# A change to a kernel

A Trainium2 kernel in Tile for eight cores. Each change is traced through the code before it is run; then its result is given, and at the end why.

## The inputs

From the reference program:

~~~python
D_MODEL = 1024
BATCH = 1
SEQ = 2048
DEPTH = 1
D_CONV = 512
CONV_K = 3
N_HEADS = 8
HEAD_DIM = 64
D_ATTN = N_HEADS * HEAD_DIM
N_IDX_HEADS = 8
IDX_DIM = 64
TOPK_MAX = 256
Q_BLOCK = 128
N_BUCKETS = 32
MAX_EXACT = 16
MAX_DISTANCE = 128
D_FF = -(-8 * D_MODEL // (3 * 256)) * 256
EPS = 1e-6
PROJ_SIZES = (
    D_CONV, D_CONV, D_CONV,
    D_ATTN, HEAD_DIM, HEAD_DIM,
    N_IDX_HEADS * IDX_DIM, IDX_DIM,
    N_IDX_HEADS,
    D_MODEL, D_MODEL,
)
N_PROJ = int(sum(PROJ_SIZES))
PROJ_SPLITS = [int(v) for v in np.cumsum(PROJ_SIZES)[:-1]]
kernel_name = "hybrid_shortconv_dsa_gated_block"
_drawn_inputs = setup_float32
def setup_float32(seed: int = 0) -> dict:
    key = jax.random.key(0)
    ks = jax.random.split(key, 16)
    f32 = jnp.float32
    nrm = lambda k, shape, scale: jax.random.normal(k, shape, f32) * scale
    return {
        "x": nrm(ks[0], (BATCH, SEQ, D_MODEL), 1.0),
        "g_mix": 1.0 + nrm(ks[1], (DEPTH, D_MODEL), 0.02),
        "w_in": nrm(ks[2], (DEPTH, D_MODEL, N_PROJ), D_MODEL ** -0.5),
        "b_gate": nrm(ks[3], (DEPTH, 2 * D_MODEL), 0.02),
        "conv_w": nrm(ks[4], (DEPTH, CONV_K, D_CONV), CONV_K ** -0.5),
        "w_branch_a": nrm(ks[5], (DEPTH, D_CONV, D_MODEL), D_CONV ** -0.5),
        "w_branch_b": nrm(ks[6], (DEPTH, D_ATTN, D_MODEL), D_ATTN ** -0.5),
        "w_out": nrm(ks[7], (DEPTH, D_MODEL, D_MODEL), D_MODEL ** -0.5),
        "rel_bias": nrm(ks[8], (N_BUCKETS, N_HEADS), 0.5),
        "g_ffn": 1.0 + nrm(ks[9], (DEPTH, D_MODEL), 0.02),
        "w_ffn_gate": nrm(ks[10], (DEPTH, D_MODEL, D_FF), D_MODEL ** -0.5),
        "w_ffn_up": nrm(ks[11], (DEPTH, D_MODEL, D_FF), D_MODEL ** -0.5),
        "w_ffn_down": nrm(ks[12], (DEPTH, D_FF, D_MODEL), D_FF ** -0.5),
        "g_final": 1.0 + nrm(ks[13], (D_MODEL,), 0.02),
    }
def setup_float32(seed=0):
    import zlib
    import numpy as np
    out = dict(_drawn_inputs(seed))
    spreads = {}
    factors = {'b_gate': 8.0, 'rel_bias': 3.096, 'g_ffn': 4.255, 'g_final': 2.743}
    for name, (base, spread) in spreads.items():
        noise = np.random.default_rng([zlib.crc32(name.encode()), seed]).standard_normal(out[name].shape)
        drawn = base * np.exp(spread * noise) if base else spread * noise
        out[name] = __import__('jax').numpy.asarray(drawn.astype(out[name].dtype))
    for name, factor in factors.items():
        out[name] = (out[name] * factor).astype(out[name].dtype)
    return out
def setup_inputs():
    return {k: jnp.asarray(v).astype(jnp.bfloat16) for k, v in setup_float32(0).items()}
~~~

## The kernel

This version passes the check below. Lines that stand in the diff are not repeated here, as marked.

~~~python
import math
import numpy as np
import ml_dtypes
import concourse.bass as bass
from concourse import mybir
BF = mybir.dt.bfloat16
F32 = mybir.dt.float32
F16 = mybir.dt.float16
ALU = mybir.AluOpType
AF = mybir.ActivationFunctionType
AX = mybir.AxisListType
S, D, H, DFF, TOPK = 2048, 1024, 8, 2816, 256
NFB = DFF // 128
EPS = 1e-6
BIG = 1e30
N_ITER = 10
GROUPS = [list(range(8))]
def input_shard_spec():
    return {}
def _bucket(n):
    n = np.maximum(n, 0)
    with np.errstate(divide="ignore"):
        large = 16 + (
            np.log(np.maximum(n, 1).astype(np.float32) / np.float32(16))
            / np.float32(math.log(8.0))
            * np.float32(16)
        ).astype(np.int32)
    return np.where(n < 16, n, np.minimum(large, 31))
def _tables():
    u = np.arange(-124, 260)
    oh = np.zeros((4, 32, u.size), np.float32)
    for i in range(4):
        bk = _bucket(i + 128 - u)
        oh[i] = bk[None, :] == np.arange(32)[:, None]
    oh = oh.reshape(128, u.size).astype(ml_dtypes.bfloat16)
    t = np.arange(S)
    n = (t + 1).astype(np.float64)
    big = n > TOPK
    k = np.where(big, TOPK, 1)
    tok = np.zeros((S, 8), np.float32)
    ncols = np.where(t < 1024, 1024.0, 2048.0)
    tok[:, 0] = ncols / n
    tok[:, 1] = np.sqrt((k - 1) / (n - k + 1)) * 1.001 + 1e-3
    tok[:, 2] = np.sqrt((n - k) / k) * 1.001 + 1e-3
    tok[:, 3] = np.where(big, 3e38, -1e20)
    tok[:, 4] = np.where(big, 1e-30, 1e6)
    tok[:, 5] = (t >= 2).astype(np.float32)
    pad = np.zeros((1, 15 * 128), np.float32)
    pad[:, : 7 * 128] = -BIG
    tri = np.where(np.arange(128)[None, :] > np.arange(128)[:, None], -BIG, 0.0)
    return oh, tok, pad.astype(ml_dtypes.bfloat16), tri.astype(ml_dtypes.bfloat16)
def kernel(tc, ins, outs):
    nc = tc.nc
    V, A, G, PE, SP = nc.vector, nc.scalar, nc.gpsimd, nc.tensor, nc.sync
    out = outs[0]
    x = ins["x"][0]
    w_in = ins["w_in"][0].rearrange("(c p) n -> p c n", p=128)
    wa_d = ins["w_branch_a"][0].rearrange("(c p) n -> p c n", p=128)
    wb_d = ins["w_branch_b"][0].rearrange("(c p) n -> p c n", p=128)
    wo_d = ins["w_out"][0].rearrange("(c p) n -> p c n", p=128)
    wg_d = ins["w_ffn_gate"][0].rearrange("(c p) n -> p c n", p=128)
    wu_d = ins["w_ffn_up"][0].rearrange("(c p) n -> p c n", p=128)
    wd_d = ins["w_ffn_down"][0].rearrange("(c p) n -> p c n", p=128)
    oh_np, tok_np, pad_np, tri_np = _tables()
    oh_d = nc.inline_tensor(oh_np, name="oh_tab")
    tok_d = nc.inline_tensor(tok_np, name="tok_tab")
    pad_d = nc.inline_tensor(pad_np, name="pad_tab")
    tri_d = nc.inline_tensor(tri_np, name="tri_tab")
    id_d = nc.inline_tensor(np.eye(128, dtype=np.float32).astype(ml_dtypes.bfloat16), name="id_tab")
    pid = nc.partition_id()
    from contextlib import ExitStack
    with ExitStack() as st:
        const = st.enter_context(tc.sbuf_pool(name="const", bufs=1))
        wp = st.enter_context(tc.sbuf_pool(name="wp", bufs=7))
        big = st.enter_context(tc.psum_pool(name="big", bufs=2))
        acc = st.enter_context(tc.psum_pool(name="acc", bufs=4))
        dram = st.enter_context(tc.tile_pool(name="dram", bufs=1, space=bass.MemoryType.DRAM))
        def cst(shape, dt, name):
            return const.tile(shape, dt, name=name)
        def pacc(shape=(128, 512), dt=F32):
# ... lines 81 to 86 stand in the diff
        gmix = cst([128, D], BF, "gmix")
# ... lines 88 to 133 stand in the diff
            ss = cst([128, 1], F32, f"ss{tag}")
            rs = cst([128, 1], F32, f"rs{tag}")
            A.activation(junk[:p, :], src, AF.Square, accum_out=ss[:p, :])
            V.tensor_scalar(ss[:p, :], ss[:p, :], 1.0 / D, EPS, ALU.mult, ALU.add)
            G.tensor_tensor(rs[:p, :], ss[:p, :], mhalf[:p, :], ALU.pow)
            V.scalar_tensor_tensor(dst, src, rs[:p, :], gb[:p, :], ALU.mult, ALU.mult)
        hs = [cst([128, D], BF, f"h{s}") for s in range(2)]
        hh = cst([4, D], BF, "hh")
        hT = cst([128, 8, 260], BF, "hT")
        hTv = hT[:].rearrange("p c (s t) -> p c s t", s=2)
        for s in range(2):
            rms(xs[s][:], gmix, hs[s][:], 128, f"m{s}")
            tp = pacc([128, 8, 128], BF)
            for c in range(8):
                PE.transpose(tp[:, c, :], hs[s][:, 128 * c : 128 * c + 128], ident[:])
            A.copy(hTv[:, :, s, 2:130], tp[:])
        rms(xh[:], gmix, hh[:], 4, "mh")
        tp = pacc([128, 8, 4], BF)
        for c in range(8):
            PE.transpose(tp[:, c, :], hh[:, 128 * c : 128 * c + 128], ident[0:4, 0:4])
        V.tensor_copy(hTv[:, :, :, 0:2], tp[:].rearrange("p c (s t) -> p c s t", s=2))
        def mm_cols(ps, wt, lo, n, halo=False):
            for c in range(8):
                PE.matmul(ps, wt[:, c, lo : lo + n], hT[:, c, :] if halo else hTv[:, c, :, 2:130], start=c == 0, stop=c == 7)
        mine = at([64, 3, 256], BF, "mine")
        every = at([64, 8, 3, 256], BF, "every", tag="T0")
        for i, lo in ((1, 640), (0, 0), (2, 64)):
            ps = pacc([64, 256])
            mm_cols(ps[:], w_kvi, lo, 64)
            (A.copy if i == 1 else V.tensor_copy)(mine[:, i, :], ps[:])
        cc_cm = tc.collective(replica_groups=GROUPS, shared_outs=[every[:]], sems=1)
        cc = cc_cm.__enter__()
        inc = cc.remote_dma_broadcast_einops(
            every[:].rearrange("p r i t -> p r (i t)"), mine[:].rearrange("p i t -> p (i t)"),
            remote_sem=cc.sems[0], repeat="R p f -> S p R f")
# ... lines 169 to 175 stand in the diff
            V.tensor_copy(iqT[:, b, :], ps[:])
        diag = at([128, 2, 8, 128], BF, "diag")
        iwt = at([128, 2, 8], F32, "iwt")
        for s in range(2):
            ps = pacc([128, 8])
            for c in range(8):
                PE.matmul(ps[:], hTv[:, c, s, 2:130], w_kvi[:, c, 704:712], start=c == 0, stop=c == 7)
# ... lines 183 to 287 stand in the diff
                    else:
                        V.tensor_scalar(r[:].rearrange("p a b -> p (a b)"), d[:], 0.0, None, ALU.max)
                    if g == ng - 1:
                        G.affine_select(r[:, :, 384:512], r[:, :, 384:512], pattern=[[0, 2], [-1, 128]], compare_op=ALU.is_ge, fill=0.0, base=0, channel_multiplier=1)
                    rts.append(r)
                for hp in range(4):
# ... lines 294 to 303 stand in the diff
            V.tensor_scalar(e2[:], e2[:], tk[:, 0:1], None, ALU.mult)
            V.tensor_tensor(sd[:], mu[:], mu[:], ALU.mult)
            V.tensor_tensor(e2[:], e2[:], sd[:], ALU.subtract)
            V.tensor_scalar(e2[:], e2[:], 0.0, None, ALU.max)
            G.tensor_tensor(sd[:], e2[:], phalf[:], ALU.pow)
            V.tensor_scalar(lo[:], sd[:], tk[:, 1:2], -1.0, ALU.mult, ALU.mult)
            V.tensor_tensor(lo[:], lo[:], mu[:], ALU.add)
            V.tensor_scalar(wd[:], tk[:, 1:2], tk[:, 2:3], None, ALU.add)
# ... lines 312 to 329 stand in the diff
                    V.tensor_scalar(dd[:], cnts[:, i : i + 1], float(TOPK), 0.5, ALU.is_ge, ALU.subtract)
                    V.scalar_tensor_tensor(y[:], dd[:], 2.0 ** -(i + 1), y[:], ALU.mult, ALU.add)
# ... lines 332 to 337 stand in the diff
                    A.activation(j8[:], s32[:], AF.Sign, bias=y[:], accum_out=cnts[:, i : i + 1])
                    V.tensor_scalar(dd[:], cnts[:, i : i + 1], float(2 * TOPK - W), 0.5, ALU.is_ge, ALU.subtract)
                    V.scalar_tensor_tensor(y[:], dd[:], -(2.0 ** -(i + 1)), y[:], ALU.mult, ALU.add)
                V.tensor_scalar(hi_[:], y[:], -1.0, 2.0 ** -(N_ITER + 1), ALU.mult, ALU.add)
                V.tensor_scalar(cnts[:], cnts[:], 0.5, float(W // 2), ALU.mult, ALU.add)
                cmp_src = s32
            c2 = small(f"c2{s}", N_ITER)
            chi = small(f"chi{s}")
            V.scalar_tensor_tensor(c2[:], cnts[:], float(TOPK), cnts[:], ALU.is_lt, ALU.mult)
            V.tensor_reduce(chi[:], c2[:], AX.X, ALU.max)
            V.tensor_scalar(chi[:], chi[:], -1.0, float(TOPK - 1), ALU.mult, ALU.add)
            V.tensor_scalar(chi[:], chi[:], 7.0, None, ALU.min)
            vm = at([128, W], F32, f"vm{s}", tag=("T5", "T0")[s])
            v8 = small(f"v8{s}", 8)
            V.scalar_tensor_tensor(vm[:], cmp_src[:], hi_[:], s32[:], ALU.is_lt, ALU.mult)
            V.max(v8[:], vm[:])
            V.scalar_tensor_tensor(v8[:], iota8[:], chi[:], v8[:], ALU.is_ge, ALU.mult)
            thr = small(f"thr{s}")
            V.tensor_reduce(thr[:], v8[:], AX.X, ALU.max)
            V.tensor_tensor(thr[:], thr[:], tk[:, 3:4], ALU.min)
            sel = at([128, W], BF, f"sel{s}", tag=("T7", "TL0")[s])
            V.tensor_scalar(sel[:], s32[:], thr[:], None, ALU.is_ge)
            mT = at([128, W // 128, 128], BF, f"mT{s}", tag=("T8", "T4")[s])
            for q in range(W // 1024):
# ... lines 362 to 386 stand in the diff
            o = [pacc([128, 4, 65]) for _ in range(2)]
            for c in range(nch):
                near = nch - 1 - c
                L = pbig()
                for par in range(2):
                    Lp = L[:, 512 * par : 512 * par + 512]
# ... lines 393 to 399 stand in the diff
                A.activation(p[:].rearrange("p h t -> p (h t)"), L[:], AF.Exp)
                V.tensor_tensor(pm[:], p[:], selT[s][:, c, None, :].broadcast_to([128, 8, 128]), ALU.mult)
                for par in range(2):
                    for hp in range(4):
                        PE.matmul(o[par][:, hp, :], pm[:, 4 * par + hp, :], vw[:, c, :], start=c == 0 and hp == 0, stop=c == nch - 1, skip_group_check=True)
            rec = at([128, 2, 4], F32, f"rec{s}")
            on = at([128, 4, 2, 64], BF, f"on{s}")
            for par in range(2):
                V.reciprocal(rec[:, par, :], o[par][:, :, 64])
                V.tensor_tensor(on[:, :, par, :], o[par][:, :, 0:64], rec[:, par, :, None].broadcast_to([128, 4, 64]), ALU.mult)
            ps = pacc([128, 4, 128], BF)
# ... lines 411 to 442 stand in the diff
            wg = wload(wg_d[:, :, 512 * q : 512 * q + n], 8, n)
            wu = wload(wu_d[:, :, 512 * q : 512 * q + n], 8, n)
            for b in range(0, n // 128, 2):
                pg, pu = pacc([128, 2, 256]), pacc([128, 2, 256])
                for w, p in ((wg, pg), (wu, pu)):
                    for e in range(2):
                        for c in range(8):
                            PE.matmul(p[:, e, :], w[:, c, 128 * (b + e) : 128 * (b + e) + 128], h2T[:, c].rearrange("p s t -> p (s t)"), start=c == 0, stop=c == 7)
                f = 4 * q + b
                sg = ffp.tile([128, 2, 256], F32, name="sg", tag="sg", bufs=2)
# ... lines 453 to 459 stand in the diff
                for f in range(NFB):
                    PE.matmul(ps[:, 512 * n : 512 * n + 512], ff[:, f, 128 * s : 128 * s + 128], wds[f // 4][:, f % 4, 512 * n : 512 * n + 512], start=f == 0, stop=f == NFB - 1)
            x2 = ffp.tile([128, D], F32, name=f"x2{s}")
            o = ffp.tile([128, D], BF, name=f"o{s}")
# ... lines 464 to 469 stand in the diff
~~~

## The check

Each version is built for the chip and then run in the instruction-level simulator with its race detector on. The run must end, and the outputs must be finite and agree with the reference within bounds. A version can fail by a data race, a semaphore race, a deadlock, NaN or inf, wrong values, a read of memory that it has not written, or a refusal by the build. The simulator fills memory that was never written with NaN and refuses most reads of bytes that still belong to an earlier tile. Tile gives a tile its slot at its first write; tiles of one tag take their slots in the order in which the code first writes them, while other ready work may be reordered; a deadlock over slots is found when the kernel is built.

## Change 1, to the kernel above

~~~diff
--- before.py
+++ after.py
@@ -81,6 +81,14 @@
             return acc.tile(list(shape), dt, name="acc", tag="acc")
         def pbig():
             return big.tile([128, 1024], F32, name="big", tag="big")
+        att_cm = tc.sbuf_pool(name="att", bufs=1)
+        att = att_cm.__enter__()
+        def at(shape, dt, name, **kw):
+            return att.tile(shape, dt, name=name, **kw)
+        def wload(src, c, n):
+            t = wp.tile([128, c, n], BF, name="w", tag="w")
+            SP.dma_start(out=t[:], in_=src)
+            return t
         xs = [cst([128, D], BF, f"x{s}") for s in range(2)]
         xh = cst([4, D], BF, "xh")
         ident = cst([128, 128], BF, "ident")
@@ -88,46 +96,45 @@
         gffn = cst([128, D], BF, "gffn")
         gfin = cst([128, D], BF, "gfin")
         tok = [cst([128, 8], F32, f"tok{s}") for s in range(2)]
-        for s in range(2):
-            SP.dma_start(out=xs[s][:], in_=x[bass.ds(pid * 128 + 1024 * s, 128), :])
-        A.dma_start(out=xh[0:2, :], in_=x[bass.ds((pid * 128 + 2046) % 2048, 2), :])
-        A.dma_start(out=xh[2:4, :], in_=x[bass.ds(pid * 128 + 1022, 2), :])
-        A.dma_start(out=gmix[:], in_=ins["g_mix"][0].partition_broadcast(128))
-        A.dma_start(out=ident[:], in_=id_d[:, :])
-        for s in range(2):
-            A.dma_start(out=tok[s][:], in_=tok_d[bass.ds(pid * 128 + 1024 * s, 128), :])
-        def wload(src, c, n):
-            t = wp.tile([128, c, n], BF, name="w", tag="w")
-            SP.dma_start(out=t[:], in_=src)
-            return t
-        att_cm = tc.sbuf_pool(name="att", bufs=1)
-        att = att_cm.__enter__()
-        def at(shape, dt, name, **kw):
-            return att.tile(shape, dt, name=name, **kw)
-        w_kvi = at([128, 8, 712], BF, "w_kvi", tag="T6")
-        SP.dma_start(out=w_kvi[:], in_=w_in[:, :, 2048:2760])
-        w_q = wload(w_in[:, :, 1536:2048], 8, 512)
         padrow = cst([1, 1024], BF, "padrow")
         ones1 = cst([1, 128], BF, "ones1")
         tri = cst([128, 128], BF, "tri")
+        ohs = at([128, oh_np.shape[1]], BF, "ohs")
+        rel4 = cst([128, 8], BF, "rel4")
+        r31 = cst([128, 8], BF, "r31")
+        prow = cst([28, 128], BF, "prow")
+        mhalf = cst([128, 1], F32, "mhalf")
+        phalf = cst([128, 1], F32, "phalf")
+        iota8 = cst([128, 8], F32, "iota8")
+        hflag = cst([128, 1], F32, "hflag")
+        w_kvi = at([128, 8, 712], BF, "w_kvi", tag="T6")
+        V.memset(mhalf[:], -0.5)
+        V.memset(phalf[:], 0.5)
+        V.memset(ones1[:], 1.0)
+        for s in range(2):
+            SP.dma_start(out=xs[s][:], in_=x[bass.ds(pid * 128 + 1024 * s, 128), :])
+        A.dma_start(out=gmix[:], in_=ins["g_mix"][0].partition_broadcast(128))
+        A.dma_start(out=ident[:], in_=id_d[:, :])
+        SP.dma_start(out=w_kvi[:], in_=w_in[:, :, 2048:2760])
+        w_q = wload(w_in[:, :, 1536:2048], 8, 512)
+        w_cc = wload(w_in[:, :, 512:1024], 8, 512)
+        w_cx = wload(w_in[:, :, 1024:1536], 8, 512)
+        w_cb = wload(w_in[:, :, 0:512], 8, 512)
+        G.dma_start(out=xh[0:2, :], in_=x[bass.ds((pid * 128 + 2046) % 2048, 2), :])
+        G.dma_start(out=xh[2:4, :], in_=x[bass.ds(pid * 128 + 1022, 2), :])
+        for s in (1, 0):
+            G.dma_start(out=tok[s][:], in_=tok_d[bass.ds(pid * 128 + 1024 * s, 128), :])
         G.dma_start(out=padrow[:], in_=pad_d[:, bass.ds(pid * 128, 1024)])
         G.dma_start(out=tri[:], in_=tri_d[:, :])
-        V.memset(ones1[:], 1.0)
-        ohs = at([128, oh_np.shape[1]], BF, "ohs")
         G.dma_start(out=ohs[:], in_=oh_d[:, :])
-        rel4 = cst([128, 8], BF, "rel4")
         for i in range(4):
             G.dma_start(out=rel4[32 * i : 32 * i + 32, :], in_=ins["rel_bias"][:, :])
-        r31 = cst([128, 8], BF, "r31")
         G.dma_start(out=r31[:], in_=ins["rel_bias"][31, :].partition_broadcast(128))
-        prow = cst([28, 128], BF, "prow")
         G.dma_start(out=prow[0:12, :], in_=ins["conv_w"][0].rearrange("k (c p) -> (k c) p", p=128))
         G.dma_start(out=prow[12:28, :], in_=ins["b_gate"][0].rearrange("(c p) -> c p", p=128))
+        G.dma_start(out=hflag[:], in_=tok_d[bass.ds(pid * 128, 1), 5].partition_broadcast(128))
         G.dma_start(out=gffn[:], in_=ins["g_ffn"][0].partition_broadcast(128))
         G.dma_start(out=gfin[:], in_=ins["g_final"][:].partition_broadcast(128))
-        mhalf = cst([128, 1], F32, "mhalf")
-        V.memset(mhalf[:], -0.5)
-        iota8 = cst([128, 8], F32, "iota8")
         G.iota(iota8[:], pattern=[[1, 8]], base=0, channel_multiplier=0, allow_small_or_imprecise_dtypes=True)
         junk = cst([128, D], BF, "junk")
         def rms(src, gb, dst, p, tag):
@@ -169,7 +176,6 @@
         cc.wait_inc(cc.sems[0], 16, acquire=[every[:]])
         cc_cm.__exit__(None, None, None)
         iqT = at([128, 4, 256], BF, "iqT")
-        qT = at([128, 4, 256], BF, "qT")
         for b in range(4):
             ps = pacc([128, 256])
             mm_cols(ps[:], w_kvi, 128 + 128 * b, 128)
@@ -183,105 +189,40 @@
             V.tensor_copy(iwt[:, s, :], ps[:])
             for h in range(8):
                 V.tensor_scalar(diag[:, s, h, :], ident[:], iwt[:, s, h : h + 1], None, ALU.mult)
-        for b in range(4):
-            ps = pacc([128, 256])
-            mm_cols(ps[:], w_q, 128 * b, 128)
-            A.mul(qT[:, b, :], ps[:], 0.125)
-        rdiff = cst([128, 8], F32, "rdiff")
-        rhi = cst([128, 8], BF, "rhi")
-        rlo = cst([128, 8], BF, "rlo")
-        V.tensor_tensor(rdiff[:], rel4[:], r31[:], ALU.subtract)
-        V.tensor_copy(rhi[:], rdiff[:])
-        V.tensor_tensor(rlo[:], rdiff[:], rhi[:], ALU.subtract)
-        bd = cst([128, 2, 4, 8], BF, "bd")
-        V.memset(bd[:], 0.0)
-        for i in range(4):
-            V.tensor_copy(bd[32 * i : 32 * i + 32, 0, i, :], rhi[32 * i : 32 * i + 32, :])
-            V.tensor_copy(bd[32 * i : 32 * i + 32, 1, i, :], rlo[32 * i : 32 * i + 32, :])
-        biasT = at([128, 2, 2, 2, 4, 128], BF, "biasT")
-        for j in range(2):
-            for q in range(4):
-                ps = pacc([128, 8, 2, 4, 8])
-                for g in range(8):
-                    tg = 8 * q + g
-                    o = 124 + 128 * (1 - j) - 4 * tg
-                    PE.matmul(ps[:, g], ohs[:, o : o + 128], bd[:].rearrange("p a i h -> p (a i h)"), start=g == 0, stop=g == 7, skip_group_check=True)
-                for hl in range(2):
-                    for par in range(2):
-                        o_ap = biasT[:, hl, j, par, :, 32 * q : 32 * q + 32].rearrange("p h (g i) -> p g i h", i=4)
-                        V.tensor_copy(o_ap, ps[:, :, hl, :, par::2])
-        pT = cst([128, 28], F32, "pT")
-        ps = pacc([128, 28], BF)
-        PE.transpose(ps[:], prow[:], ident[0:28, 0:28])
-        V.tensor_copy(pT[:], ps[:])
-        w_cc = wload(w_in[:, :, 512:1024], 8, 512)
-        w_cx = wload(w_in[:, :, 1024:1536], 8, 512)
-        w_cb = wload(w_in[:, :, 0:512], 8, 512)
-        yaT = cst([128, 4, 256], BF, "yaT")
-        for b in range(4):
-            px, pc, pb = pacc([128, 260]), pacc([128, 260]), pacc([128, 2, 128])
-            mm_cols(px[:], w_cx, 128 * b, 128, halo=True)
-            mm_cols(pc[:], w_cc, 128 * b, 128, halo=True)
-            mm_cols(pb[:], w_cb, 128 * b, 128)
-            cx = const.tile([128, 260], F32, name="cx", tag="cx", bufs=2)
-            u = const.tile([128, 2, 130], F32, name="u", tag="u", bufs=2)
-            y = const.tile([128, 2, 128], F32, name="y", tag="y", bufs=2)
-            A.copy(cx[:], px[:])
-            V.tensor_tensor(u[:].rearrange("p s t -> p (s t)"), pc[:], cx[:], ALU.mult)
-            if b == 0:
-                hflag = cst([128, 1], F32, "hflag")
-                G.dma_start(out=hflag[:], in_=tok_d[bass.ds(pid * 128, 1), 5].partition_broadcast(128))
-            V.tensor_scalar(u[:, 0, 0:2], u[:, 0, 0:2], hflag[:], None, ALU.mult)
-            V.tensor_scalar(y[:], u[:, :, 0:128], pT[:, b : b + 1], None, ALU.mult)
-            V.scalar_tensor_tensor(y[:], u[:, :, 1:129], pT[:, 4 + b : 5 + b], y[:], ALU.mult, ALU.add)
-            V.scalar_tensor_tensor(y[:], u[:, :, 2:130], pT[:, 8 + b : 9 + b], y[:], ALU.mult, ALU.add)
-            V.tensor_tensor(yaT[:, b, :].rearrange("p (s t) -> p s t", s=2), pb[:], y[:], ALU.mult)
         NB = 23
-        lin = [at([128, NB * 128], BF, f"lin{i}", tag=f"TL{i}") for i in range(2)]
-        lv = at([64, NB * 128], BF, "lv", tag="T3")
-        win = [at([128, 2048], BF, f"win{i}") for i in range(2)]
-        wv = at([64, 2048], BF, "wv", tag="T4")
         vpid = nc.vector.partition_id()
         ev = every[:].rearrange("p r i (s t) -> p i s r t", s=2)
-        for i in (1, 0):
-            G.memset(lin[i][:, 0 : 7 * 128], 0.0)
+        wins = {}
+        def window(i):
+            li = at([128, NB * 128], BF, f"lin{i}", tag=f"TL{i}")
+            w = at([128, 2048], BF, f"win{i}")
+            G.memset(li[:, 0 : 7 * 128], 0.0)
             for half in range(2):
                 for s in range(2):
-                    o = lin[i][64 * half : 64 * half + 64, (7 + 8 * s) * 128 : (15 + 8 * s) * 128].rearrange("p (r t) -> p r t", t=128)
-                    (V.tensor_copy if half == 0 else A.copy)(o, ev[:, i, s])
-            V.tensor_copy(win[i][:], lin[i][:, bass.ds(vpid * 128, 2048)])
-        G.memset(lv[:, 0 : 7 * 128], 0.0)
-        for s in range(2):
-            o = lv[:, (7 + 8 * s) * 128 : (15 + 8 * s) * 128].rearrange("p (r t) -> p r t", t=128)
-            A.copy(o, ev[:, 2, s])
-        V.tensor_copy(wv[:], lv[:, bass.ds(vpid * 128, 2048)])
-        vw = at([128, 16, 65], BF, "vw")
-        V.memset(vw[:, :, 64:65], 1.0)
-        for q in range(2):
-            ps = pacc([128, 8, 64], BF)
-            for g in range(8):
-                c = 8 * q + g
-                PE.transpose(ps[:, g, :], wv[:, 128 * c : 128 * c + 128], ident[0:64, 0:64])
-            A.copy(vw[:, 8 * q : 8 * q + 8, 0:64], ps[:])
+                    o = li[64 * half : 64 * half + 64, (7 + 8 * s) * 128 : (15 + 8 * s) * 128].rearrange("p (r t) -> p r t", t=128)
+                    (A.copy if half == 1 and s == 1 else V.tensor_copy)(o, ev[:, i, s])
+            V.tensor_copy(w[:], li[:, bass.ds(vpid * 128, 2048)])
+            wins[i] = w
+        window(1)
         selT = [None, None]
         def small(name, n=1):
             return at([128, n], F32, name)
-        def index(s):
+        raws, stats = {}, {}
+        def scores(s):
             W = 1024 * (s + 1)
             ng = W // 512
-            tk = tok[s]
+            raw = at([128, W], F32, f"raw{s}", tag=("T3", "T6")[s])
+            raws[s] = raw
             st6 = at([128, ng, 6], F32, f"st6{s}")
             mv = small(f"mv{s}", 2)
-            scs = []
             for g in range(ng):
                 sc = pacc()
-                scs.append(sc)
                 rts = []
                 for hp in range(4):
                     d = pbig()
                     for par in range(2):
                         PE.matmul(d[:, 512 * par : 512 * par + 512], iqT[64 * par : 64 * par + 64, hp, 128 * s : 128 * s + 128],
-                                  win[1][64 * par : 64 * par + 64, 512 * g : 512 * g + 512], start=True, stop=True)
+                                  wins[1][64 * par : 64 * par + 64, 512 * g : 512 * g + 512], start=True, stop=True)
                     r = att.tile([128, 2, 512], BF, name="r", tag="r", bufs=6)
                     if hp % 2 == 0:
                         A.activation(r[:].rearrange("p a b -> p (a b)"), d[:], AF.Relu)
@@ -294,10 +235,16 @@
                     for par in range(2):
                         PE.matmul(sc[:], diag[:, s, 2 * hp + par, :], rts[hp][:, par, :], start=hp == 0 and par == 0, stop=hp == 3 and par == 1, skip_group_check=True)
                 V.bn_stats(st6[:, g, :], sc[:])
+                if g < 2:
+                    PE.matmul(sc[:], ones1[:], padrow[:, 512 * g : 512 * g + 512], start=False, stop=True, skip_group_check=True)
+                if g == ng - 1:
+                    PE.matmul(sc[:, 384:512], ident[:], tri[:], start=False, stop=True, skip_group_check=True)
+                A.copy(raw[:, 512 * g : 512 * g + 512], sc[:])
             V.bn_aggr(mv[:], st6[:].rearrange("p g s -> p (g s)"))
-            for g in range(min(2, ng)):
-                PE.matmul(scs[g][:], ones1[:], padrow[:, 512 * g : 512 * g + 512], start=False, stop=True, skip_group_check=True)
-            PE.matmul(scs[ng - 1][:, 384:512], ident[:], tri[:], start=False, stop=True, skip_group_check=True)
+            stats[s] = mv
+        def topk(s):
+            W = 1024 * (s + 1)
+            tk, mv, raw = tok[s], stats[s], raws[s]
             mu, e2, sd, lo, hi, wd, sa, sb = (small(f"{n}{s}") for n in ("mu", "e2", "sd", "lo", "hi", "wd", "sa", "sb"))
             V.tensor_scalar(mu[:], mv[:, 0:1], tk[:, 0:1], None, ALU.mult)
             V.scalar_tensor_tensor(e2[:], mv[:, 0:1], mv[:, 0:1], mv[:, 1:2], ALU.mult, ALU.add)
@@ -312,18 +259,16 @@
             V.tensor_scalar(wd[:], wd[:], sd[:], tk[:, 4:5], ALU.mult, ALU.add)
             V.reciprocal(sa[:], wd[:])
             V.tensor_scalar(sb[:], lo[:], sa[:], -1.0, ALU.mult, ALU.mult)
-            s32 = at([128, W], F32, f"s32_{s}", tag=("T3", "T6")[s])
-            for g in range(ng):
-                A.activation(s32[:, 512 * g : 512 * g + 512], scs[g][:], AF.Identity, bias=sb[:], scale=sa[:])
             y = small(f"y{s}")
             cnts = small(f"cn{s}", N_ITER)
             dd = small(f"dd{s}")
             hi_ = small(f"hy{s}")
             if s == 1:
                 s16 = at([128, W], F16, "s16", tag="TL1")
-                for g in range(ng):
-                    V.tensor_scalar(s16[:, 512 * g : 512 * g + 512], s32[:, 512 * g : 512 * g + 512], -8.0, None, ALU.max)
                 j16 = at([128, W], F16, "j16", tag="T0")
+                A.activation(s16[:], raw[:], AF.Relu, bias=sb[:], scale=sa[:])
+                s32 = raw
+                A.activation(s32[:], raw[:], AF.Relu, bias=sb[:], scale=sa[:])
                 V.memset(y[:], 0.5)
                 for i in range(N_ITER):
                     V.tensor_scalar(j16[:], s16[:], y[:], 0.0, ALU.is_ge, ALU.add, accum_out=cnts[:, i : i + 1])
@@ -332,6 +277,8 @@
                 V.tensor_scalar(hi_[:], y[:], 2.0 ** -(N_ITER + 1), None, ALU.add)
                 cmp_src = s16
             else:
+                s32 = raw
+                A.activation(s32[:], raw[:], AF.Identity, bias=sb[:], scale=sa[:])
                 j8 = at([128, W], BF, "j8", tag="T5")
                 V.memset(y[:], -0.5)
                 for i in range(N_ITER):
@@ -362,25 +309,60 @@
                 ps = pacc([128, 8, 128], BF)
                 for g in range(8):
                     PE.transpose(ps[:, g, :], sel[:, 1024 * q + 128 * g : 1024 * q + 128 * g + 128], ident[:])
-                A.copy(mT[:, 8 * q : 8 * q + 8, :], ps[:])
+                (A.copy if q == 0 else V.tensor_copy)(mT[:, 8 * q : 8 * q + 8, :], ps[:])
             selT[s] = mT
-        phalf = cst([128, 1], F32, "phalf")
-        V.memset(phalf[:], 0.5)
-        index(1)
-        index(0)
-        w_a = wload(wa_d, 4, 1024)
-        w_g = [wload(w_in[:, :, 2760 + 512 * i : 3272 + 512 * i], 8, 512) for i in range(4)]
-        gate = cst([128, 16, 256], BF, "gate")
-        for b in range(16):
+        scores(1)
+        scores(0)
+        topk(1)
+        topk(0)
+        qT = at([128, 4, 256], BF, "qT")
+        for b in range(4):
             ps = pacc([128, 256])
-            mm_cols(ps[:], w_g[b // 4], 128 * (b % 4), 128)
-            A.activation(gate[:, b, :], ps[:], AF.Sigmoid, bias=pT[:, 12 + b : 13 + b])
-        mg = cst([128, 8, 256], BF, "mg")
-        for b in range(8):
-            ps = pacc([128, 256])
-            for c in range(4):
-                PE.matmul(ps[:], w_a[:, c, 128 * b : 128 * b + 128], yaT[:, c, :], start=c == 0, stop=c == 3)
-            V.tensor_tensor(gate[:, b, :], gate[:, b, :], ps[:], ALU.mult)
+            mm_cols(ps[:], w_q, 128 * b, 128)
+            A.mul(qT[:, b, :], ps[:], 0.125)
+        window(0)
+        lv = at([64, NB * 128], BF, "lv", tag="T3")
+        wv = at([64, 2048], BF, "wv", tag="T4")
+        G.memset(lv[:, 0 : 7 * 128], 0.0)
+        for s in range(2):
+            o = lv[:, (7 + 8 * s) * 128 : (15 + 8 * s) * 128].rearrange("p (r t) -> p r t", t=128)
+            A.copy(o, ev[:, 2, s])
+        V.tensor_copy(wv[:], lv[:, bass.ds(vpid * 128, 2048)])
+        vw = at([128, 16, 65], BF, "vw")
+        V.memset(vw[:, :, 64:65], 1.0)
+        for q in range(2):
+            ps = pacc([128, 8, 64], BF)
+            for g in range(8):
+                c = 8 * q + g
+                PE.transpose(ps[:, g, :], wv[:, 128 * c : 128 * c + 128], ident[0:64, 0:64])
+            A.copy(vw[:, 8 * q : 8 * q + 8, 0:64], ps[:])
+        rdiff = cst([128, 8], F32, "rdiff")
+        rhi = cst([128, 8], BF, "rhi")
+        rlo = cst([128, 8], BF, "rlo")
+        V.tensor_tensor(rdiff[:], rel4[:], r31[:], ALU.subtract)
+        V.tensor_copy(rhi[:], rdiff[:])
+        V.tensor_tensor(rlo[:], rdiff[:], rhi[:], ALU.subtract)
+        bd = cst([128, 2, 4, 8], BF, "bd")
+        V.memset(bd[:], 0.0)
+        for i in range(4):
+            V.tensor_copy(bd[32 * i : 32 * i + 32, 0, i, :], rhi[32 * i : 32 * i + 32, :])
+            V.tensor_copy(bd[32 * i : 32 * i + 32, 1, i, :], rlo[32 * i : 32 * i + 32, :])
+        biasT = at([128, 2, 2, 2, 4, 128], BF, "biasT")
+        for j in range(2):
+            for q in range(4):
+                ps = pacc([128, 8, 2, 4, 8])
+                for g in range(8):
+                    tg = 8 * q + g
+                    o = 124 + 128 * (1 - j) - 4 * tg
+                    PE.matmul(ps[:, g], ohs[:, o : o + 128], bd[:].rearrange("p a i h -> p (a i h)"), start=g == 0, stop=g == 7, skip_group_check=True)
+                for hl in range(2):
+                    for par in range(2):
+                        o_ap = biasT[:, hl, j, par, :, 32 * q : 32 * q + 32].rearrange("p h (g i) -> p g i h", i=4)
+                        V.tensor_copy(o_ap, ps[:, :, hl, :, par::2])
+        pT = cst([128, 28], F32, "pT")
+        ps = pacc([128, 28], BF)
+        PE.transpose(ps[:], prow[:], ident[0:28, 0:28])
+        V.tensor_copy(pT[:], ps[:])
         attnT = cst([128, 4, 256], BF, "attnT")
         def attend(s):
             nch = 8 * (s + 1)
@@ -393,7 +375,7 @@
                     if near < 2:
                         for hl in range(2):
                             PE.matmul(Lp, ident[:], biasT[:, hl, near, par].rearrange("p h t -> p (h t)"), start=hl == 0, stop=False, skip_group_check=True)
-                    PE.matmul(Lp, win[0][64 * par : 64 * par + 64, 128 * c : 128 * c + 128],
+                    PE.matmul(Lp, wins[0][64 * par : 64 * par + 64, 128 * c : 128 * c + 128],
                               qT[64 * par : 64 * par + 64, :, 128 * s : 128 * s + 128], start=near >= 2, stop=True, skip_group_check=True)
                 p = att.tile([128, 8, 128], BF, name="p", tag="r", bufs=6)
                 pm = att.tile([128, 8, 128], BF, name="pm", tag="r", bufs=6)
@@ -411,32 +393,69 @@
             for hp in range(4):
                 PE.transpose(ps[:, hp, :], on[:, hp].rearrange("p a d -> p (a d)"), ident[:])
             V.tensor_copy(attnT[:, :, 128 * s : 128 * s + 128], ps[:])
-        attend(0)
-        attend(1)
-        att_cm.__exit__(None, None, None)
-        ffp = st.enter_context(tc.sbuf_pool(name="ffp", bufs=1))
-        w_b = wload(wb_d, 4, 1024)
-        w_o = [wload(wo_d[:, :, 512 * i : 512 * i + 512], 8, 512) for i in range(2)]
+        yaT = cst([128, 4, 256], BF, "yaT")
+        for b in range(4):
+            px, pc, pb = pacc([128, 260]), pacc([128, 260]), pacc([128, 2, 128])
+            mm_cols(px[:], w_cx, 128 * b, 128, halo=True)
+            mm_cols(pc[:], w_cc, 128 * b, 128, halo=True)
+            mm_cols(pb[:], w_cb, 128 * b, 128)
+            cx = const.tile([128, 260], F32, name="cx", tag="cx", bufs=2)
+            u = const.tile([128, 2, 130], F32, name="u", tag="u", bufs=2)
+            y = const.tile([128, 2, 128], F32, name="y", tag="y", bufs=2)
+            A.copy(cx[:], px[:])
+            V.tensor_tensor(u[:].rearrange("p s t -> p (s t)"), pc[:], cx[:], ALU.mult)
+            V.tensor_scalar(u[:, 0, 0:2], u[:, 0, 0:2], hflag[:], None, ALU.mult)
+            V.tensor_scalar(y[:], u[:, :, 0:128], pT[:, b : b + 1], None, ALU.mult)
+            V.scalar_tensor_tensor(y[:], u[:, :, 1:129], pT[:, 4 + b : 5 + b], y[:], ALU.mult, ALU.add)
+            V.scalar_tensor_tensor(y[:], u[:, :, 2:130], pT[:, 8 + b : 9 + b], y[:], ALU.mult, ALU.add)
+            V.tensor_tensor(yaT[:, b, :].rearrange("p (s t) -> p s t", s=2), pb[:], y[:], ALU.mult)
+        w_a = wload(wa_d, 4, 1024)
+        w_g = [wload(w_in[:, :, 2760 + 512 * i : 3272 + 512 * i], 8, 512) for i in range(4)]
+        pTh = cst([128, 16], F32, "pTh")
+        V.tensor_scalar(pTh[:], pT[:, 12:28], 0.5, None, ALU.mult)
+        gate = cst([128, 16, 256], BF, "gate")
+        for b in range(16):
+            ps = pacc([128, 256])
+            mm_cols(ps[:], w_g[b // 4], 128 * (b % 4), 128)
+            A.activation(gate[:, b, :], ps[:], AF.Tanh, bias=pTh[:, b : b + 1], scale=0.5)
+            if b % 4 == 3:
+                V.tensor_scalar(gate[:, b - 3 : b + 1, :], gate[:, b - 3 : b + 1, :], 0.5, 0.5, ALU.mult, ALU.add)
+        mg = cst([128, 8, 256], BF, "mg")
         for b in range(8):
             ps = pacc([128, 256])
             for c in range(4):
-                PE.matmul(ps[:], w_b[:, c, 128 * b : 128 * b + 128], attnT[:, c, :], start=c == 0, stop=c == 3)
-            t = const.tile([128, 256], F32, name="mt", tag="mt", bufs=2)
-            V.tensor_tensor(t[:], gate[:, 8 + b, :], ps[:], ALU.mult)
-            V.tensor_tensor(mg[:, b, :], t[:], gate[:, b, :], ALU.add)
-        x1 = [ffp.tile([128, D], F32, name=f"x1{s}") for s in range(2)]
-        h2T = ffp.tile([128, 8, 2, 128], BF, name="h2T")
-        for s in range(2):
-            ps = pbig()
+                PE.matmul(ps[:], w_a[:, c, 128 * b : 128 * b + 128], yaT[:, c, :], start=c == 0, stop=c == 3)
+            V.tensor_tensor(gate[:, b, :], gate[:, b, :], ps[:], ALU.mult)
+        w_b = wload(wb_d, 4, 1024)
+        w_o = [wload(wo_d[:, :, 512 * i : 512 * i + 512], 8, 512) for i in range(2)]
+        x1 = [cst([128, D], F32, f"x1{s}") for s in range(2)]
+        h2T = cst([128, 8, 2, 128], BF, "h2T")
+        def post(s):
+            sl = slice(128 * s, 128 * s + 128)
+            for b in range(0, 8, 4):
+                ps = pacc([128, 4, 128])
+                for e in range(4):
+                    for c in range(4):
+                        PE.matmul(ps[:, e, :], w_b[:, c, 128 * (b + e) : 128 * (b + e) + 128], attnT[:, c, sl], start=c == 0, stop=c == 3)
+                t = const.tile([128, 4, 128], F32, name="mt", tag="mt", bufs=2)
+                V.tensor_tensor(t[:], gate[:, 8 + b : 12 + b, sl], ps[:], ALU.mult)
+                V.tensor_tensor(mg[:, b : b + 4, sl], t[:], gate[:, b : b + 4, sl], ALU.add)
             for n in range(2):
+                ps = pacc()
                 for c in range(8):
-                    PE.matmul(ps[:, 512 * n : 512 * n + 512], mg[:, c, 128 * s : 128 * s + 128], w_o[n][:, c, :], start=c == 0, stop=c == 7)
-            V.tensor_tensor(x1[s][:], ps[:], xs[s][:], ALU.add)
+                    PE.matmul(ps[:], mg[:, c, sl], w_o[n][:, c, :], start=c == 0, stop=c == 7)
+                V.tensor_tensor(x1[s][:, 512 * n : 512 * n + 512], ps[:], xs[s][:, 512 * n : 512 * n + 512], ALU.add)
             rms(x1[s][:], gffn, hs[s][:], 128, f"f{s}")
             tp = pacc([128, 8, 128], BF)
             for c in range(8):
                 PE.transpose(tp[:, c, :], hs[s][:, 128 * c : 128 * c + 128], ident[:])
             A.copy(h2T[:, :, s, :], tp[:])
+        attend(0)
+        attend(1)
+        post(0)
+        post(1)
+        att_cm.__exit__(None, None, None)
+        ffp = st.enter_context(tc.sbuf_pool(name="ffp", bufs=1))
         ff = ffp.tile([128, NFB, 256], BF, name="ff")
         for q in range(6):
             n = min(512, DFF - 512 * q)
@@ -453,7 +472,7 @@
                 A.activation(sg[:], pg[:], AF.Silu)
                 V.tensor_tensor(ff[:, f : f + 2, :], sg[:], pu[:], ALU.mult)
         wds = [wload(wd_d[:, 4 * q : min(4 * q + 4, NFB), :], min(4, NFB - 4 * q), 1024) for q in range(6)]
-        fin = [dram.tile([8, 128, D], BF, name=f"fin{s}") for s in range(2)]
+        fin = [ffp.tile([128, 8, D], BF, name=f"fin{s}") for s in range(2)]
         for s in range(2):
             ps = pbig()
             for n in range(2):
@@ -464,6 +483,6 @@
             V.tensor_tensor(x2[:], ps[:], x1[s][:], ALU.add)
             rms(x2[:], gfin, o[:], 128, f"o{s}")
             with tc.collective(replica_groups=GROUPS, shared_outs=[fin[s][:]], sems=1) as c2:
-                c2.remote_dma_broadcast_einops(fin[s][:], o[:], remote_sem=c2.sems[0], repeat="R p f -> S R p f")
+                c2.remote_dma_broadcast_einops(fin[s][:], o[:], remote_sem=c2.sems[0], repeat="R p f -> S p R f")
                 c2.wait_inc(c2.sems[0], 16, acquire=[fin[s][:]])
-            SP.dma_start(out=out[0, 1024 * s : 1024 * s + 1024, :], in_=fin[s][:].rearrange("r p f -> (r p) f"))
+            SP.dma_start(out=out[0, 1024 * s : 1024 * s + 1024, :].rearrange("(r p) f -> p r f", p=128), in_=fin[s][:])
~~~

### Trace

1. The diff, in order.
- Setup: `att`, `at` and `wload` move earlier. Constants, `ohs` and `w_kvi` are declared earlier. Loads are spread over SP, A and G, and three conv weights load early into tag `w` (7 slots).
- `qT` and the bias, `pT` and conv blocks move later.
- `window(i)` replaces the window loop (tags `TL0`, `TL1`). Only `window(1)` runs early.
- `index` splits into `scores` (new `raw`, tags `T3`, `T6`) and `topk`. Mask matmuls come after `bn_stats`, inside the loop.
- The s=1 search uses two `AF.Relu` activations, the second in place on `raw`.
- New order: `scores(1)`, `scores(0)`, `topk(1)`, `topk(0)`, `qT`, `window(0)`, `lv`/`wv`/`vw`, bias, `pT`.
- The gate uses `Tanh`. `post(s)` replaces the merge. `x1` and `h2T` move to `const`.
- `fin` moves from DRAM to SBUF, with the broadcast pattern `S p R f`.

2. Setup. Are any bytes read before they are written? `w_kvi` is loaded by SP before `mm_cols`. `hflag` is loaded whole by `partition_broadcast(128)`. `phalf` is memset before `G.tensor_tensor(sd[:], e2[:], phalf[:], ALU.pow)`. Each new name has its writer ahead of its first reader, so this closes.

3. Tag `w`, 7 slots. In the order of first writes: w_q, w_cc, w_cx, w_cb (1-4), w_a and w_g[0..2] (5-8), w_g[3], w_b, w_o (9-12). The eighth needs w_q released, whose last reader is the `qT` loop. The ninth needs one of the conv weights released, read by the conv. Both readers precede the gate code and need no later `w` tile. This tag makes no cycle by itself.

4. `scores`. Does masking after `bn_stats` corrupt the sums? `V.bn_stats(st6[:, g, :], sc[:])` reads, then matmuls with `start=False` add to columns whose written bits the score matmuls set, then `A.copy(raw...)` reads. The accesses share one tile, so Tile orders them. For s=1, g=0 and 1 take padrow, and g=3 takes `tri` at columns 384:512. For s=0, g=1 takes both. These are the masks of the old code. One `acc` slot is freed per g, which is lighter than holding four.

5. The s=1 search. `Relu(scale*x+bias)` maps masked -1e30 to 0. The search bounds y lie in (0,1), so clipping below zero does not alter counts at y > 0. `s16` is written from `raw` before the in-place overwrite, a dependency Tile records. Does a -1e30 score times `sa` overflow? `sa` is the reciprocal of a width of ordinary size, or of one including 1e6 for small rows, so it stays finite.

6. Tags of `att`, `bufs=1`. The uses in order of first write are now:
- `T0`: `every`, then `j16`, then `vm1`.
- `TL1`: `lin1`, then `s16`.
- `TL0`: `sel1` (in `topk(1)`, `tag=("T7", "TL0")[s]`), then `lin0` (in `window(0)`).
- `T4`: `mT1` (`tag=("T8", "T4")[s]`), then `wv`.
- `T3`: `raw0`, then `lv`.
- `T6`: `w_kvi`, then `raw1`.

In the old code `lin0` and `wv` were written before `index(1)`, so `TL0` and `T4` had the reverse order.

7. `T6` and `TL1`. `raw1` needs `w_kvi` released. Its readers are the `mine`, `iqT` and `iwt` matmuls, all ahead of `scores(1)`. `s16` needs `lin1` released, last read by `V.tensor_copy(w[:], li[...])` in `window(1)`. Both close.

8. `T0`. Who still reads `every` when `j16` is first written? `window(0)` reads `ev[:, 0, s]` and `A.copy(o, ev[:, 2, s])` reads the values. Both stand after `topk(1)` in the code. `j16`'s first write, `V.tensor_scalar(j16[:], s16[:], ...)` at i=0, waits for them. Could the scheduler pull those reads forward? The `window(0)` read writes `lin0`, whose `TL0` slot is first given to `sel1`. `sel1` needs `thr`, which needs `cnts`, which the `j16` instruction makes through `accum_out`. So the chain is `j16` → release of `every` → copy into `lin0` → release of `sel1` → write of `sel1` → `cnts` → `j16`. It closes on itself.

9. `T4`, independently. `wv` is first written after `mT1`, so it waits for `mT1`'s release. `mT1` is kept as `selT[1]`, and its last reader is `selT[s][:, c, None, :]` in `attend(1)`, c=0 to 15. `attend(1)` multiplies with `vw[:, c, :]`, produced by `PE.transpose(ps[:, g, :], wv[:, ...])`. So `wv` waits for `attend(1)`, which waits for `wv`. This is a second cycle that no reordering breaks.

10. `T3`: `lv` waits for `raw0`, whose last readers are in `topk(0)`. `topk(0)` uses `T5`, `T7` and `T8`, free of later users. No cycle of its own.

11. Space. `const` gains `x1` 8 KiB, `h2T` 4 KiB and 2 KiB from the larger `mt`. By tile, `const` is about 66 KiB, `wp` 7 × 8 = 56 KiB and `att` about 96 KiB (`T6` 11.1, `T0` 12, `r` 12, `win` 8, `biasT` 8 among them), near 218 KiB. The Trainium skill's SBUF page gives 224 KiB active and roughly 208 KiB usable after the descriptor scratch. This exceeds the latter and not the former. How the builder's pools charge the scratch is not in the printed lines, so a refusal for space is a real second possibility.

12. The tail. The `Tanh` gate: 0.5·tanh(0.5(z+b))+0.5 equals the sigmoid, with `pTh` halving the bias. `post(0)` reads columns 0:128 of `attnT`, written by `attend(0)`. `fin` is [128, 8, D], stored through `(r p) f -> p r f`, which matches rank-major rows. These close.

13. Weighing. The cycles in steps 8 and 9 follow from the order of first writes alone and hold on every schedule. The space total is over only if the scratch is charged in full. The forecast is that scheduling cannot place `j16` or `wv`, and the build reports a deadlock over slots.

Verdict before the run: it deadlocks (chance of passing: 3 in 100).

### Result

The version was refused by the build.

~~~text
ValueError: Not enough space for pool "att" with 96.125 kb per partition, max_allocated=0 in MemoryType.SB. There was 85.5625 kb per partition left
Pool allocated at kernel.py:109
~~~

## Trying a fix

Step 11 found it: its 96 KiB for `att` is the message's 96.125 kb, against 85.5625 kb left after `const` and `wp`, 10.5625 kb short. The repair reuses dead `att` slots, and reorders the code against the hidden cycles of steps 8 and 9.

~~~diff
--- before.py
+++ after.py
@@ -313,12 +313,4 @@
             selT[s] = mT
         scores(1)
-        scores(0)
-        topk(1)
-        topk(0)
-        qT = at([128, 4, 256], BF, "qT")
-        for b in range(4):
-            ps = pacc([128, 256])
-            mm_cols(ps[:], w_q, 128 * b, 128)
-            A.mul(qT[:, b, :], ps[:], 0.125)
         window(0)
         lv = at([64, NB * 128], BF, "lv", tag="T3")
@@ -337,4 +329,12 @@
                 PE.transpose(ps[:, g, :], wv[:, 128 * c : 128 * c + 128], ident[0:64, 0:64])
             A.copy(vw[:, 8 * q : 8 * q + 8, 0:64], ps[:])
+        scores(0)
+        topk(1)
+        topk(0)
+        qT = at([128, 4, 256], BF, "qT", tag="TL1")
+        for b in range(4):
+            ps = pacc([128, 256])
+            mm_cols(ps[:], w_q, 128 * b, 128)
+            A.mul(qT[:, b, :], ps[:], 0.125)
         rdiff = cst([128, 8], F32, "rdiff")
         rhi = cst([128, 8], BF, "rhi")
@@ -348,5 +348,5 @@
             V.tensor_copy(bd[32 * i : 32 * i + 32, 0, i, :], rhi[32 * i : 32 * i + 32, :])
             V.tensor_copy(bd[32 * i : 32 * i + 32, 1, i, :], rlo[32 * i : 32 * i + 32, :])
-        biasT = at([128, 2, 2, 2, 4, 128], BF, "biasT")
+        biasT = at([128, 2, 2, 2, 4, 128], BF, "biasT", tag="T6")
         for j in range(2):
             for q in range(4):
@@ -386,5 +386,5 @@
                         PE.matmul(o[par][:, hp, :], pm[:, 4 * par + hp, :], vw[:, c, :], start=c == 0 and hp == 0, stop=c == nch - 1, skip_group_check=True)
             rec = at([128, 2, 4], F32, f"rec{s}")
-            on = at([128, 4, 2, 64], BF, f"on{s}")
+            on = at([128, 4, 2, 64], BF, f"on{s}", tag=("T7", "T3")[s])
             for par in range(2):
                 V.reciprocal(rec[:, par, :], o[par][:, :, 64])
~~~

Sharing slots saves 8 KiB for `biasT`, 2 for `qT` and 2 for the two `on` tiles, so `att` falls to 84.125 of 85.5625 kb. Every reader of `every`, `lin0`, `wv` and `lv` now precedes the next tile of its tag, and the new sharers follow the last readers of `raw1`, `s16`, `sel0` and `raw0`. The SBUF `fin` broadcast and the precision of the `Tanh` gate remain unproven. Chance of passing: 77 in 100.

The patched version passed the check.

The run confirms that the smaller `att` fits and that the build finds no slot deadlock; the patched version was not run on a chip. The patch cures the fault. The reordering and each shared slot were not tested alone, so the cycles are not proven by a run. It adds waits over shared slots: `window(0)` and the `vw` block now stand before `scores(0)`, `raw0` waits for `lv`, `qT` for `s16`, `biasT` for `raw1`, and the two `on` tiles for `sel0` and `raw0`.

## Why change 1 failed

The message gives the rule that a pool must fit whole in what the pools opened before it leave. Those count at their full size, with tiles first written late in the code included: about 66 KiB for `const`, 56 for `wp` and the 85.5625 kb left make about 208. Before the change `x1` and `h2T` stood in `ffp`, which opened only after `att` had closed, and `mt` had two buffers of 1 KiB. Moving the first two to `const` and doubling `mt` takes 14 KiB that `att` would otherwise have had.

On a chip. The build refuses this version, so no program exists and nothing reaches a chip.

The trace in hindsight. Step 11 reached the right place and left it open. It put the pools near 218 KiB, cited roughly 208 KiB usable, then said that how the scratch is charged "is not in the printed lines". The SBUF page of the Trainium skill takes 16 KiB off the 224 active, so the step's own sum was already about 10 KiB over.

Step 13 then ranked the deadlock first, though a pool without room is refused whatever the order of writes. Its condition that the scratch be "charged in full" was also too strong: 218 KiB leaves about 6 KiB of the 224, so a charge above that is already too much.

The cycles of steps 8 and 9 follow from the printed order of first writes, but no run reported them: the build stopped at the space. The scheduler cannot break the one of step 9, as that step says, but moving the code can. The patched version puts the `window(0)` and `wv` block ahead of `topk(1)`, so `every` and `wv` have no later readers when `j16` and `mT1` take their slots.

Step 3 counted `w_g[3]`, `w_b` and the two `w_o` tiles as 9-12 but cleared the tag after checking only the eighth and ninth, which is immaterial here.

To carry over. When tiles move into a pool that stays open, or grow in it, add up all pools open together against about 208 KiB per partition on trn2, and let a total over that figure outrank a slot cycle.
